# A change to a kernel

A Trainium2 kernel in Tile. Each change is traced through the code before it is run; then its result is given, and at the end why.

## The inputs

From the reference program:

~~~python
D_MODEL = 1024
BATCH = 1
SEQ = 256
DEPTH = 2
GRID_W = 64
EPS = 1e-6
NA_HEADS = 8
NA_HEAD_DIM = 64
NA_WIN_R = 8
NA_WIN_C = 16
NA_QCOLS = 16
NA_KCOLS = 2 * NA_WIN_C
GLA_HEADS = 4
GLA_DK = 64
GLA_DV = 128
GLA_GATE_RANK = 16
GLA_GATE_TAU = 16.0
GLA_CHUNK = 64
MLA_HEADS = 4
MLA_Q_RANK = 256
MLA_KV_RANK = 256
MLA_NOPE = 128
MLA_ROPE = 64
MLA_V = 128
MLA_QBLOCK = 128
ROPE_THETA = 10000.0
D_FF = 2816
N_BRANCH = 3
NA_W = NA_HEADS * NA_HEAD_DIM
GLA_QK_W = GLA_HEADS * GLA_DK
GLA_V_W = GLA_HEADS * GLA_DV
MLA_QK_HEAD = MLA_NOPE + MLA_ROPE
MLA_V_W = MLA_HEADS * MLA_V
IN_SPLITS = (NA_W, NA_W, NA_W,
             GLA_QK_W, GLA_QK_W, GLA_V_W, GLA_V_W, GLA_GATE_RANK, GLA_GATE_RANK,
             MLA_Q_RANK, MLA_KV_RANK, MLA_ROPE,
             N_BRANCH * D_MODEL)
D_IN = 6752
HEAD_DIM = 64
D_MIX = D_MODEL
FOX_HEADS = D_MIX // (4 * HEAD_DIM)
FOX_WIDTH = FOX_HEADS * HEAD_DIM
CONV_CH = D_MIX // 4
CONV_TAPS = 31
NSA_HEADS = D_MIX // (2 * HEAD_DIM)
def setup_inputs(seed=0):
    out = dict(first_inputs(seed))
    for name, value in second_inputs(seed + 1).items():
        if name != "x":
            out[name + "_2"] = value
    return out
def setup_inputs(seed=0):
    import zlib
    import numpy as np
    out = dict(_drawn_inputs(seed))
    spreads = {}
    factors = {'na_q_norm': 7.321,
     'na_k_norm': 7.357,
     'na_rpb': 3.915,
     'gla_gf_bias': 3.577,
     'gla_gb_bias': 3.606,
     'mla_cq_norm': 8.0,
     'mla_ckv_norm': 8.0,
     'mla_q_norm': 8.0,
     'mla_k_norm': 8.0,
     'norm_g_2': 6.583,
     'conv_b_2': 6.529,
     'conv_ln_g_2': 8.0,
     'conv_ln_b_2': 8.0,
     'cmp_pe_k_2': 8.0,
     'cmp_pe_v_2': 4.428,
     'final_g_2': 7.493,
     'gla_gb_up': 2.815}
    for name, (base, spread) in spreads.items():
        noise = np.random.default_rng([zlib.crc32(name.encode()), seed]).standard_normal(out[name].shape)
        drawn = base * np.exp(spread * noise) if base else spread * noise
        out[name] = jnp.asarray(drawn.astype(out[name].dtype))
    for name, factor in factors.items():
        out[name] = (out[name] * factor).astype(out[name].dtype)
    return out
~~~

## The kernel

This version passes the check below. Parts that the changes do not touch are left out, as marked.

~~~python
from contextlib import ExitStack
import numpy as np
import concourse.bass as bass
import concourse.tile as tile
from concourse import mybir
from concourse.masks import make_identity
F32 = mybir.dt.float32
F32R = mybir.dt.float32r
BF16 = mybir.dt.bfloat16
U32 = mybir.dt.uint32
AF = mybir.ActivationFunctionType
OP = mybir.AluOpType
AX = mybir.AxisListType
P = 128
T = 256
D = 1024
KD = 8
FF = 2816
NF = 22
W2CUT = ((0, 7), (7, 7), (14, 8))
EPS = 1e-6
NEG = -1e30
SPARE = 128
STREAM, LOAD = ((0, 0),), ((16, 112), (80, 112))
BIG = 3e38
UNITS = "a0 a1 a2 a3 f0 b0 f1 b1 b2 b3".split()
class Pack:
    def __init__(self):
        self.at, self.parts, self.n = {}, [], 0
    def add(self, name, a):
        a = np.asarray(a, np.float32).reshape(P, -1)
        self.at[name] = (self.n, self.n + a.shape[1])
        self.parts.append(a)
        self.n += a.shape[1]
    def array(self):
        return np.concatenate(self.parts, 1)
def chunks(v):
    return np.asarray(v).reshape(-1, P).T
def rows(v):
    v = np.asarray(v).reshape(1, -1)
    return np.broadcast_to(v, (P, v.shape[1]))
def constants():
    c = Pack()
    i = np.arange(P)
    same = (i[:, None] // 64) == (i[None, :] // 64)
# ... lines 46 to 57 left out
    def cs(half, theta, expo):
        inv = (theta ** (-expo)).astype(np.float32)
        ang = t.astype(np.float32)[:, None] * inv[None, :]
        ang = ang.astype(np.float64)
        f = lambda a: a.astype(np.float32).reshape(2, P, half).transpose(1, 0, 2)
        return f(np.cos(ang)), f(np.sin(ang))
# ... lines 64 to 71 left out
    e[:30] = np.tile(16 * np.arange(15) + 31, 2)
    at = lambda a: a.transpose(1, 0, 2).reshape(T, 16)[e]
# ... lines 74 to 82 left out
def constants_2():
    c = Pack()
    i, h, t = np.arange(P), np.arange(4), np.arange(T)
    bd = np.broadcast_to((i[:, None] // 32 == h)[:, :, None], (P, 4, 64))
    c.add("bd", np.where(bd, 1.0, 0.0))
    tri = np.stack([((tb * P + i)[:, None] <= t[None, :]) for tb in range(2)], 1)
    c.add("cumT", np.where(tri, -1.0, 0.0))
    return c.array()
def masks_u32():
    i = np.arange(P)
    same = (i[:, None] // 64) == (i[None, :] // 64)
    r, q = i[:, None], i[None, :]
    return np.concatenate([same & (r <= q), same & (r > q)], 1).astype(np.uint32)
def lay(I):
    I = {k: np.asarray(v) for k, v in I.items()}
    A = {}
# ... lines 99 to 107 left out
    def aform(w, per):
        n = w.shape[1]
        return w.reshape(KD // per, per, P, n).transpose(0, 2, 1, 3).reshape(KD // per, P, per * n)
    def bform(w, per):
        k, m = w.shape[0] // P, w.shape[1] // P
        return w.reshape(k, P, m // per, per, P).transpose(2, 1, 3, 0, 4).reshape(m // per, P, per * k * P)
    def quarters(w):
        return w.reshape(2, 4, P, 4, 2, P).transpose(0, 3, 2, 4, 1, 5).reshape(2, 4, P, 1024)
    mA, mM, uq, ukv, mG, mB, mO, p1, up, rpb = ([] for _ in range(10))
    for l in range(2):
# ... lines 118 to 120 left out
        mA.append(np.stack([aform(x, 2) for x in (col(9, 10), col(1), col(0), col(2), col(3, 4), col(5), col(6))]))
# ... lines 122 to 134 left out
        p.add("naq", np.tile(I["na_q_norm"][l], 2))
        p.add("nak", np.tile(I["na_k_norm"][l], 2))
# ... lines 137 to 194 left out
def fl(a):
    n = len(a.shape)
    return a if n == 2 else a.rearrange("p a b -> p (a b)" if n == 3 else "p a b c -> p (a b c)")
def cut(a, n):
    return a.rearrange("p (n d) -> p n d", n=n)
def wide(a, n):
    return a.unsqueeze(2).broadcast_to([a.shape[0], a.shape[1], n])
def over(a, n):
    return a.unsqueeze(1).broadcast_to([a.shape[0], n, a.shape[1]])
def tok(tb):
    return slice(tb * P, (tb + 1) * P)
class Kernel:
    LOOK = 2
    def __init__(s, es, tc, i, names):
        s.tc, s.nc, s.i, s.names = tc, tc.nc, i, names
        s.V, s.A, s.G, s.T = tc.nc.vector, tc.nc.scalar, tc.nc.gpsimd, tc.nc.tensor
        s.cp = es.enter_context(tc.tile_pool(name="cp", bufs=1))
        s.wp = es.enter_context(tc.tile_pool(name="wp", bufs=2))
        s.kp = es.enter_context(tc.tile_pool(name="kp", bufs=2))
        s.pd = es.enter_context(tc.tile_pool(name="pd", bufs=3, space=bass.MemoryType.PSUM))
        s.pa = es.enter_context(tc.tile_pool(name="pa", bufs=5, space=bass.MemoryType.PSUM))
        s.tasks, s.now, s.todo, s.there = [], 0, [], set()
    def C(s, name, shape, dt=F32):
        return s.cp.tile(shape, dt, tag=name, name=name)
    def W(s, tag, shape, dt=F32, bufs=2):
        return s.kp.tile(shape, dt, tag=tag, name=tag, bufs=bufs)
    def K2(s, name, shape, dt=F32):
        return s.kp.tile(shape, dt, tag="k2", name=name, bufs=12)
    def B4(s, name, shape, dt=F32):
        return s.kp.tile(shape, dt, tag="b4", name=name, bufs=13)
    def M2(s, name, shape, dt=F32):
        return s.kp.tile(shape, dt, tag="m2", name=name, bufs=5)
    def D(s):
        return s.pd.tile([P, 512], F32, tag="d", name="pd")
    def S(s):
        return s.pa.tile([P, 512], F32, tag="a", name="pa")
    def Y(s):
        return s.B4("yh", [P, 4, T], F32R), s.B4("yl", [P, 4, T], F32R)
    def stream(s, slabs):
        s.slabs, s.loaded, s.ready, s.pos, s.nslab = slabs, [], [], 0, 0
    def fetch(s, between=(None,), q=None):
# ... lines 236 to 239 left out
        raw = s.wp.tile([P, 1024], F32, tag="raw", name="raw", bufs=5)
        w = cols // len(between)
        for j, f in enumerate(between):
            a = slice(j * w, (j + 1) * w)
            (q or s.nc.sync).dma_start(raw[:, a], src[:, a])
            if f:
                f()
        s.loaded.append((raw, cols, gain, places))
    def convert(s, n=1):
        if not s.loaded:
            return
        raw, cols, gain, places = s.loaded.pop(0)
        H, L = (s.wp.tile([P, 1024 + SPARE], F32R, tag=n, name=n, bufs=3)[:, o:o + 1024] for n, o in zip("HL", places[s.nslab % len(places)]))
# ... lines 253 to 255 left out
        def high(g, a):
            s.A.activation(H[:, a], raw[:, a], AF.Copy, **({} if g is None else {"scale": g}))
        def low(g, a):
            if g is None:
                s.V.tensor_tensor(L[:, a], raw[:, a], H[:, a].bitcast(F32), OP.subtract)
            else:
                s.V.scalar_tensor_tensor(L[:, a], raw[:, a], g, H[:, a].bitcast(F32), OP.mult, OP.subtract)
        parts = [(g, slice(j * w, (j + 1) * w)) for j, g in enumerate(gs)]
        if n > 1:
            s.todo += [lambda f=f, p=p: f(*p) for p in parts for f in (high, low)]
# ... lines 266 to 268 left out
    def flush(s):
        while s.todo:
            s.todo.pop(0)()
    def start(s, g, load):
# ... lines 273 to 288 left out
        def squares():
            q = [s.K2("sq", [P, 512]) for _ in range(4)]
            s.ss = s.W("ss", [P, 512], bufs=1)
            for j in range(4):
                s.A.activation(q[j], fl(s.xT[:, 2 * j:2 * j + 2]), AF.Square)
                yield 1
            for a, b in ((0, 1), (2, 3), (0, 2)):
                s.G.tensor_tensor(q[a], q[a], q[b], OP.add)
            s.G.tensor_tensor(s.ss[:, :T], q[0][:, :T], q[0][:, T:], OP.add)
        s.spawn(squares())
    def take(s, ahead=True):
        s.flush()
        r = s.ready.pop(0)
        if ahead:
            s.ahead()
        return r
    def ahead(s):
        s.fetch()
        s.convert()
    def spawn(s, gen, delay=2):
        t = [s.now + delay, gen]
        s.tasks.append(t)
        return t
    def tick(s):
        s.now += 1
        if s.todo:
            s.todo.pop(0)()
        for t in list(s.tasks):
            if t[0] <= s.now and t in s.tasks:
                s.step(t)
    def step(s, t):
        d = next(t[1], None)
        if d is None:
            s.tasks.remove(t)
        else:
            t[0] = s.now + d
    def begin(s, gen):
        t = s.spawn(gen)
        s.step(t)
        return t
    def until(s, *names):
        while not s.there.issuperset(names):
            yield 1
    def busy(s, ts):
        return any(t in s.tasks for t in ts)
    def need(s, ts):
        while s.busy(ts):
            s.tick()
    def mm3(s, out, lh, ll, rh, rl, start, stop):
        s.T.matmul(out, lh, rh, start=start, stop=False)
        s.T.matmul(out, lh, rl, start=False, stop=False)
        s.T.matmul(out, ll, rh, start=False, stop=stop)
    def split(s, h, l, src):
        s.A.activation(h, src, AF.Copy)
        s.V.tensor_tensor(l, src, h.bitcast(F32), OP.subtract)
    def rs(s, out, ss, n):
        s.G.tensor_scalar(out, ss, 1.0 / n, EPS, OP.mult, OP.add)
        s.G.tensor_tensor(out, out, s.mhalf[:, : out.shape[-1]], OP.pow)
    def trans(s, src, n, out=None):
        pt = s.S() if out is None else out
        for c in range(n):
            s.T.transpose(pt[:, tok(c)], src[:, tok(c)], s.ident)
        return pt
    def xn(s, k, g, sq=True):
        s.A.activation(s.xh[:, k], s.xT[:, k], AF.Copy, scale=g[:, k:k + 1])
        s.V.scalar_tensor_tensor(s.xl[:, k], s.xT[:, k], g[:, k:k + 1], s.xh[:, k].bitcast(F32), OP.mult, OP.subtract)
        if sq:
            s.xss(k)
    def xss(s, k):
        if k % 2 == 0:
            return
        if k == 1:
            s.ss = s.W("ss", [P, 512], bufs=1)
        q = s.ss if k == 1 else s.W("sq", [P, 512], bufs=1)
        s.A.activation(q, fl(s.xT[:, k - 1:k + 1]), AF.Square)
        if k > 1:
            s.G.tensor_tensor(s.ss, s.ss, q, OP.add)
        if k == 7:
            s.G.tensor_tensor(s.ss[:, :T], s.ss[:, :T], s.ss[:, T:], OP.add)
    def stats(s, delay=4):
        m, rb = s.m, s.rb = s.W("m", [P, 2]), s.W("rb", [P, T])
        def run():
            p = s.S()
            for tb in range(2):
                s.T.matmul(p[:, tb:tb + 1], s.ss[:, tok(tb)], s.ones[:, :1], start=True, stop=True)
            yield 1
            ms = s.W("ms", [P, 2])
# ... lines 376 to 384 left out
            for tb in range(2):
                s.T.matmul(p[:, tok(tb)], s.ones, dg[:, tb], start=True, stop=True)
            yield 1
            s.A.activation(rb, p[:, :T], AF.Copy)
# ... lines 389 to 391 left out
    def group(s, cols, per, evac):
        ps = [s.D(), s.D()]
        for k0 in range(0, KD, per):
            H, L = s.take()
            for tb in range(2):
                o, t = ps[tb][:, :cols], tok(tb)
                for kk in range(per):
                    k, c = k0 + kk, slice(kk * cols, (kk + 1) * cols)
                    s.T.matmul(o, s.xh[:, k, t], H[:, c], start=(k == 0), stop=False)
                    s.T.matmul(o, s.xh[:, k, t], L[:, c], start=False, stop=False)
# ... lines 402 to 404 left out
                if k == KD - 1 and not tb:
                    ev = s.begin(evac(ps))
        return ev
    def col(s, out, nk, xh, xl, slab=None, at=0):
        H, L = slab or s.take()
        for k in range(nk):
            a = slice((at * nk + k) * P, (at * nk + k + 1) * P)
            s.mm3(out, H[:, a], L[:, a], xh(k), xl(k), k == 0, k == nk - 1)
            if k % 4 == 3:
                s.tick()
# ... lines 415 to 431 left out
        ps = [s.D(), s.D(), s.D(), s.S()]
# ... lines 433 to 454 left out
    def after(s, f, a, b):
        def run():
            yield 1
            f(a)
            f(b)
        s.begin(run())
    def ffn(s, nextg, delay=5, late=True, early=4):
        s.stats(delay)
# ... lines 463 to 465 left out
        def gated(f, p):
            while s.busy([s.stat]) or s.now < s.gate:
                yield 1
            s.gate = s.now + 2
            t = s.K2("t256", [P, T])
            s.V.tensor_tensor(t, p[:, :T], s.rb, OP.mult)
            u = s.K2("u256", [P, T])
            s.A.activation(u, t, AF.Silu)
            yield 1
            w = s.K2("w256", [P, T])
            s.V.tensor_tensor(w, p[:, T:], u, OP.mult)
            yield from s.split_late(gh[f // 4][:, f % 4], gl[f // 4][:, f % 4], w)
        for f in range(NF):
            s.begin(gated(f, s.col2(late and f == 0, s.S() if f < early else None)))
        for m in range(KD):
            p = s.D()
            for k0, n in W2CUT:
                H, L = s.take()
                for kk in range(n):
                    k, a = k0 + kk, slice(kk * P, (kk + 1) * P)
                    s.mm3(p[:, :T], H[:, a], L[:, a], gh[k // 4][:, k % 4], gl[k // 4][:, k % 4], k == 0, k == NF - 1)
                    if kk in (3, n - 1):
# ... lines 488 to 514 left out
    def na_k(s, l):
        gk = s.W("nag", [P, 1])
        s.V.tensor_scalar(gk, s.p1("naq"), s.p1("nak"), 0.125, OP.mult, OP.mult)
        def g(tb, pt):
            if tb:
                s.V.tensor_scalar(s.kT[:, :, tok(tb)], pt, gk, None, OP.mult)
            else:
                s.A.activation(s.kT[:, :, tok(tb)], pt, AF.Copy, scale=gk)
        return s.group(512, 2, s.na_norm(g))
    def na_q(s, l):
        s.na_qT = s.B4("na_qT", [P, 4, T])
        def g(tb, pt):
            s.A.activation(s.na_qT[:, :, tok(tb)], pt, AF.Copy)
        return s.group(512, 2, s.na_norm(g))
    def scaled(s, dst, name):
        def ev(ps):
            for tb in range(2):
                s.A.activation(dst[:, tb], ps[tb], AF.Copy, scale=s.m[:, tb:tb + 1])
                yield 2
            s.there.add(name)
        return ev
    def na_bias(s, l, pair):
        bias = s.W("nab", [P, 768]).rearrange("p (h r c) -> p h r c", h=2, r=6)
        s.nc.gpsimd.dma_start(bias.rearrange("p h r c -> p (h r c)"), s.i["rpb"][l, pair])
        for h in range(2):
            s.G.tensor_tensor(bias[:, h], bias[:, h], over(s.c("window"), 6), OP.add)
        return bias
    def heads_t(s, Ps):
        pts = []
        for h in range(2):
            pt = s.S()
            for kb in range(2):
                for tb in range(2):
                    s.T.transpose(pt[:, tok(2 * kb + tb)], Ps[tb][:, h, tok(kb)], s.ident)
            pts.append(pt)
        return pts
    def evac_t(s, pts, w=512, long=False):
        if long:
            b = s.B4("ptl", [P, 2, 512])
            ts = [b[:, 0], b[:, 1]]
        else:
            ts = [s.K2("pt", [P, 512]) for _ in range(2)]
        s.A.activation(ts[0][:, :w], pts[0][:, :w], AF.Copy)
        s.V.tensor_copy(ts[1][:, :w], pts[1][:, :w])
        return ts
    def scores(s, q, k, ws=(T, T), start=True):
        ps = [s.S(), s.S()]
        out = [[ps[h][:, tb * ws[0]:tb * ws[0] + ws[tb]] for h in range(2)] for tb in range(2)]
        for tb in range(2):
            for h in range(2):
                r = slice(h * 64, (h + 1) * 64)
                s.T.matmul(out[tb][h], q[r, tok(tb)], k[r, :ws[tb]], start=start or tb == 0, stop=start)
        return ps, out
    def na_pair(s, l, pair, bias, y):
        ps = s.scores(s.na_qT[:, pair], s.kT[:, pair])[1]
# ... lines 570 to 574 left out
        PT = s.evac_t(pts)
# ... lines 576 to 583 left out
    def weights(s, ps, ws, bias, gates=None, act=False):
        es, scs, st = [], [], s.W("st", [P, 8], bufs=5)
        for tb in range(2):
# ... lines 587 to 592 left out
        for tb in range(2):
# ... lines 594 to 601 left out
    def normalise(s, es, st, ws, gates=None, act=False):
        s.V.reciprocal(st[:, 4:8], st[:, 4:8])
        if gates is not None:
            s.V.tensor_tensor(cut(st[:, 4:8], 2), cut(st[:, 4:8], 2), gates, OP.mult)
        yield 1
        for tb in range(2):
            for h in range(2):
                e, r = es[tb][:, h, :ws[tb]], st[:, 4 + 2 * tb + h:5 + 2 * tb + h]
                if act or h == 0:
                    s.A.activation(e, e, AF.Copy, scale=r)
                else:
                    s.V.tensor_scalar(e, e, r, None, OP.mult)
    def plain_weights(s, ps):
        es, st = [], s.W("st", [P, 8], bufs=5)
        for h in range(2):
            s.V.tensor_reduce(cut(st[:, :4], 2)[:, :, h], cut(ps[h], 2), AX.X, OP.max, negate=True)
        yield 1
        for tb in range(2):
            e = s.K2("pe", [P, 2, T])
            for h in range(2):
                j = 2 * tb + h
                s.A.activation(e[:, h], cut(ps[h], 2)[:, tb], AF.Exp, bias=st[:, j:j + 1], accum_out=st[:, 4 + j:5 + j])
            es.append(e)
        yield 3
        yield from s.normalise(es, st, (T, T))
        return es
    def mla_c(s, l):
        s.cTh, s.cTl = s.B4("cTh", [P, 4, T], F32R), s.B4("cTl", [P, 4, T], F32R)
        def ev(ps):
            z, sq = ([s.K2(a, [P, 512]) for _ in range(2)] for a in ("z", "sq"))
            ss, r = s.W("ss16", [P, 16]), s.W("r16", [P, 16])
            for tb in range(2):
                s.A.activation(z[tb], ps[tb], AF.Copy, scale=s.m[:, tb:tb + 1])
                for j in range(2):
                    a = slice(j * T, (j + 1) * T)
                    s.A.activation(sq[tb][:, a], z[tb][:, a], AF.Square, accum_out=ss[:, 2 * tb + j:2 * tb + j + 1])
                yield 2
            s.rs(r[:, :4], ss[:, :4], T)
            yield 1
            for tb in range(2):
                s.V.tensor_tensor(cut(z[tb], 2), cut(z[tb], 2), wide(r[:, 2 * tb:2 * tb + 2], T), OP.mult)
            yield 1
            pt = [s.trans(z[tb], 4) for tb in range(2)]
            yield 3
            for tb in range(2):
                s.split(s.cTh[:, :, tok(tb)], s.cTl[:, :, tok(tb)], cut(pt[tb], 4))
        return s.group(512, 2, ev)
    def misc(s, l):
        p = s.D()
        s.col(p[:, :T], KD, lambda k: s.xh[:, k], lambda k: s.xl[:, k])
        s.misc_sb = s.W("misc", [P, T], bufs=1)
        s.V.tensor_tensor(s.misc_sb, p[:, :T], s.rb, OP.mult)
    def rope(s, e, out, x, n, C, Sn, tb):
        t, u = s.K2("rot", [P, 4, 64]), s.K2("rot2", [P, 4, 64])
        e.tensor_tensor(t[:, :n], x, over(C[:, tb], n), OP.mult)
        e.tensor_tensor(u[:, :n, 0:32], x[:, :, 32:64], over(Sn[:, tb, 0:32], n), OP.mult)
        e.tensor_tensor(u[:, :n, 32:64], x[:, :, 0:32], over(Sn[:, tb, 32:64], n), OP.mult)
        e.tensor_tensor(out, t[:, :n], u[:, :n], OP.add)
    def mla_tables(s, l):
        co, si = cut(s.c("cos1"), 2), cut(s.c("sin1"), 2)
        sc = 192.0 ** -0.5
        s.tab = {}
        for nm in ("k", "q"):
            g = s.p1("m%sr" % nm)
            if nm == "k":
                g2 = s.W("mkr2", [P, 64], bufs=1)
                s.G.tensor_scalar(g2, g, sc, None, OP.mult)
                g = g2
            C, Sn = s.W("tabC" + nm, [P, 2, 64], bufs=1), s.W("tabS" + nm, [P, 2, 64], bufs=1)
            lo, hi = slice(0, 32), slice(32, 64)
            s.G.tensor_tensor(C[:, :, lo], co, over(g[:, lo], 2), OP.mult)
            s.G.tensor_tensor(C[:, :, hi], co, over(g[:, hi], 2), OP.mult)
            s.G.tensor_tensor(Sn[:, :, lo], si, over(g[:, hi], 2), OP.mult)
            s.G.tensor_scalar(Sn[:, :, lo], Sn[:, :, lo], -1.0, None, OP.mult)
            s.G.tensor_tensor(Sn[:, :, hi], si, over(g[:, lo], 2), OP.mult)
            s.tab[nm] = (C, Sn)
        s.mgk = s.W("mgk", [P, 1])
        s.V.tensor_scalar(s.mgk, s.p1("mq"), s.p1("mk"), sc, OP.mult, OP.mult)
    def mla_kr(s, l):
        s.mla_tables(l)
        s.krs, s.kro = s.W("krs", [P, 2]), s.W("kro", [P, 2, 64], bufs=1)
        pk = s.S()
        for tb in range(2):
            s.T.transpose(pk[:, tb * 64:(tb + 1) * 64], s.misc_sb[64:128, tok(tb)], s.ident[64:128, 64:128])
        yield 2
        kr = s.W("kr", [P, 2, 64], bufs=1)
        s.A.activation(fl(kr), pk[:, :P], AF.Copy)
        for tb in range(2):
            sr = s.K2("sr", [P, 64])
            s.A.activation(sr, kr[:, tb], AF.Square, accum_out=s.krs[:, tb:tb + 1])
            s.rope(s.G, s.kro[:, tb:tb + 1], kr[:, tb:tb + 1], 1, *s.tab["k"], tb)
    def mla_up(s, l):
        s.qnT, s.knT = s.B4("qnT", [P, 4, T]), s.B4("knT", [P, 4, T])
        s.qrT = s.M2("qrT", [P, 2, T])
        s.mla_v = s.B4("mla_v", [P, 2, 512])
        r = []
        def up(ps, n, k0):
            H, L = s.take()
            for tb in range(2):
                for k in range(2):
                    c = slice(k * n, (k + 1) * n)
                    s.T.matmul(ps[tb], s.cTh[:, k0 + k, tok(tb)], H[:, c], start=(k == 0), stop=False)
                    s.T.matmul(ps[tb], s.cTh[:, k0 + k, tok(tb)], L[:, c], start=False, stop=False)
                    s.T.matmul(ps[tb], s.cTl[:, k0 + k, tok(tb)], H[:, c], start=False, stop=(k == 1))
                s.tick()
        def r_ev(pr):
            s.A.activation(fl(zr), pr, AF.Copy)
            yield 5
            s.A.activation(fl(sr), fl(zr), AF.Square)
        def q_ev(tb, pn):
            z, sq = s.K2("z", [P, 4, P]), s.K2("sq", [P, 4, P])
            s.A.activation(fl(z), pn, AF.Copy)
            yield 2
            s.A.activation(sq, z, AF.Square)
            yield 2
            ss, r4 = s.W("ss8", [P, 8], bufs=4), s.W("r4", [P, 4], bufs=4)
            s.V.tensor_reduce(ss[:, :4], sq, AX.X, OP.add)
            s.V.tensor_reduce(ss[:, 4:], cut(sr[:, tb], 4), AX.X, OP.add)
            s.V.tensor_tensor(ss[:, :4], ss[:, :4], ss[:, 4:], OP.add)
            s.rs(r4, ss[:, :4], 192)
            z4 = cut(zr[:, tb], 4)
            yield 2
            s.V.tensor_tensor(z4, z4, wide(r4, 64), OP.mult)
            ro = z4
            s.rope(s.V, ro, z4, 4, *s.tab["q"], tb)
            s.V.tensor_tensor(z, z, wide(r4, P), OP.mult)
            yield 5
            pt, pu = s.trans(fl(z), 4), s.trans(fl(ro), 2)
            yield 2
            s.A.activation(s.qnT[:, :, tok(tb)], cut(pt, 4), AF.Copy)
            s.A.activation(s.qrT[:, :, tok(tb)], cut(pu[:, :T], 2), AF.Copy)
        def k_ev(tb, pn):
            z, sq = s.K2("z", [P, 4, P]), s.K2("sq", [P, 4, P])
            s.A.activation(fl(z), pn, AF.Copy)
            yield 3
            s.A.activation(sq, z, AF.Square)
            yield 4
            ss, r4 = s.W("ss8", [P, 8], bufs=4), s.W("r4", [P, 4], bufs=4)
            s.V.tensor_reduce(ss[:, :4], sq, AX.X, OP.add)
            s.V.tensor_scalar(ss[:, :4], ss[:, :4], s.krs[:, tb:tb + 1], None, OP.add)
            s.rs(r4, ss[:, :4], 192)
            ro = s.K2("ro", [P, 4, 64])
            s.G.tensor_tensor(ro, s.kro[:, tb:tb + 1].broadcast_to([P, 4, 64]), wide(r4, 64), OP.mult)
            yield 3
            s.V.tensor_tensor(z, z, wide(r4, P), OP.mult)
            yield 1
            pt, pu = s.trans(fl(z), 4), s.trans(fl(ro), 2)
            yield 3
            s.A.activation(s.knT[:, :, tok(tb)], cut(pt, 4), AF.Copy, scale=s.mgk)
            p3 = cut(pu[:, :T], 2)
            s.V.tensor_copy(s.rT[:, :, tok(tb)], p3)
        zr, sr = s.K2("zr", [P, 2, T]), s.K2("sr", [P, 2, T])
        pr = s.D()
        up([pr[:, :T], pr[:, T:]], 256, 0)
        s.begin(r_ev(pr))
        ps = [s.D(), s.D()]
        up(ps, 512, 0)
        for tb in range(2):
            r.append(s.begin(q_ev(tb, ps[tb])))
        ps = [s.D(), s.D()]
        up(ps, 512, 2)
        for tb in range(2):
            s.V.tensor_copy(s.mla_v[:, tb], ps[tb])
        ps = [s.D(), s.D()]
        up(ps, 512, 2)
        for tb in range(2):
            r.append(s.begin(k_ev(tb, ps[tb])))
        return r
    def mla_pair(s, l, pair, y):
        ps, out = s.scores(s.qrT[:, pair], s.rT[:, pair], start=False)
        for h in range(2):
            hd = 2 * pair + h
            for tb in range(2):
                s.T.matmul(out[tb][h], s.qnT[:, hd, tok(tb)], s.knT[:, hd], start=False, stop=(tb == 1))
        yield 2
        Ps = yield from s.plain_weights(ps)
        yield 2
        pts = s.heads_t(Ps)
        yield 4
        PT = s.evac_t(pts)
        yield 1
        o = s.S()
        for h in range(2):
            for kb in range(2):
                s.T.matmul(o[:, h * T:(h + 1) * T], s.mla_v[:, kb, tok(2 * pair + h)], PT[h][:, kb * T:(kb + 1) * T], start=(kb == 0), stop=(kb == 1))
        yield 2
        a = slice(2 * pair, 2 * pair + 2)
        s.split(fl(y[0][:, a]), fl(y[1][:, a]), o)
    def gla_qk(s, l):
        s.qd, s.kd = s.B4("qd", [P, 2, 4, 2, 64]), s.B4("kd", [P, 2, 4, 2, 64])
        m8 = s.W("m8", [P, 2])
        s.V.tensor_scalar(m8, s.m, 0.125, None, OP.mult)
        def qk(ps):
            for tb in range(2):
                q = ps[tb].rearrange("p (a h d) -> p a h d", a=2, h=4).unsqueeze(3).broadcast_to([P, 2, 4, 2, 64])
                s.A.activation(s.qd[:, tb], q[:, 0], AF.Copy, scale=m8[:, tb:tb + 1])
                s.V.tensor_scalar(s.kd[:, tb], q[:, 1], s.m[:, tb:tb + 1], None, OP.mult)
                yield 2
        s.group(512, 2, qk)
    def gla_vr(s, l):
        s.gv, s.sg = s.B4("gv", [P, 2, 512]), s.B4("sg", [P, 2, 512])
        def r(ps):
            z, h = ([s.K2(a, [P, 512]) for _ in range(2)] for a in ("z", "th"))
            for tb in range(2):
                s.A.activation(z[tb], ps[tb], AF.Copy, scale=s.m[:, tb:tb + 1])
                yield 2
            for tb in range(2):
                s.A.activation(h[tb], z[tb], AF.Tanh, scale=0.5)
            yield 2
            for tb in range(2):
                s.V.scalar_tensor_tensor(s.sg[:, tb], h[tb], 1.0, z[tb], OP.add, OP.mult)
        s.group(512, 2, s.scaled(s.gv, "gv"))
        return s.group(512, 2, r)
    def gla_decay(s, l):
        g = s.gdec = s.B4("g", [P, 2, 4, 2, 64])
        gf = g.rearrange("p b h r d -> p b (h r d)")
        ps = [s.S(), s.S()]
        for tb in range(2):
            s.T.matmul(ps[tb], s.misc_sb[:, tok(tb)], s.big[:, :512], start=True, stop=True)
        yield 1
        u, a = ([s.K2(n, [P, 512]) for _ in range(2)] for n in ("u", "a"))
        for tb in range(2):
            s.V.tensor_tensor(u[tb], ps[tb], s.big[:, 512:], OP.add)
            yield 3
            s.V.scalar_tensor_tensor(a[tb], u[tb], -1.0, u[tb], OP.mult, OP.min)
            yield 1
        for tb in range(2):
            s.A.activation(a[tb], a[tb], AF.Exp)
            yield 2
        for tb in range(2):
            s.A.activation(a[tb], a[tb], AF.Ln, bias=s.one)
            yield 2
        for tb in range(2):
            s.V.scalar_tensor_tensor(gf[:, tb], u[tb], 0.0, a[tb], OP.min, OP.subtract)
    def gla(s, l, y, group):
        g = s.gdec
        qe, ke = s.B4("qe", [P, 2, 4, P]), s.B4("ke", [P, 2, 4, P])
        kend = s.B4("kend", [P, 2, 4, 2, 64])
        dec = s.W("dec", [P, 4, 4], bufs=1)
        def decays(tb):
            pb, pe = s.S(), s.S()
            for h in range(4):
                s.T.matmul(pb[0:64, tok(h)], g[:, tb, h, 0], s.c("cumf"), start=True, stop=True)
                s.T.matmul(pb[64:128, tok(h)], g[:, tb, h, 1], s.c("cumb"), start=True, stop=True)
            pe4 = pe.rearrange("p (h r d) -> p h r d", h=4, r=2)
            s.T.matmul(pe4[:, :, 0], s.c("aftf"), g[:, tb, :, 0], start=True, stop=True)
            s.T.matmul(pe4[:, :, 1], s.c("aftb"), g[:, tb, :, 1], start=True, stop=True)
            yield 2
            E, En, ec = (s.K2(n, [P, 512]) for n in ("E", "En", "ec"))
            s.A.activation(E, pb, AF.Exp)
            s.A.activation(En, pb, AF.Exp, scale=-1.0)
            s.A.activation(ec, pe, AF.Exp)
            Et = E.rearrange("p (h c t) -> p h c t", h=4, c=2)
            s.V.tensor_copy(dec[0:64, :, 2 * tb:2 * tb + 2], Et[0:64, :, :, 63])
            s.V.tensor_copy(dec[64:128, :, 2 * tb:2 * tb + 2], Et[64:128, :, :, 0])
            fr = lambda t: t[:, tb].rearrange("p h r d -> p (h r d)")
            s.G.tensor_tensor(fr(kend), fr(s.kd), ec, OP.mult)
            pq, pk = s.trans(fr(s.qd), 4), s.trans(fr(s.kd), 4)
            yield 3
            s.V.tensor_tensor(fl(qe[:, tb]), pq, E, OP.mult)
            s.V.tensor_tensor(fl(ke[:, tb]), pk, En, OP.mult)
        d = []
        for tb in range(2):
            d.append(s.begin(decays(tb)))
            yield 4
        while s.busy(d):
            yield 2
        st = [s.B4("gst", [P, 2, 4, P]) for _ in range(2)]
        S = lambda h: st[h // 2][:, h % 2]
        for x in st:
            s.G.memset(x[0:64, :, 0], 0.0)
            s.G.memset(x[64:128, :, 3], 0.0)
        f, b = slice(0, 64), slice(64, 128)
        def states(hp):
            U = [s.S(), s.S()]
            for h in range(2):
                for c in range(4):
                    half, tb, hh = c % 2, c // 2, 2 * hp + h
                    r = (f, b)[half]
                    s.T.matmul(U[half][:, tok(h * 2 + tb)], kend[r, tb, hh].rearrange("p r d -> p (r d)"), s.gv[r, tb, tok(hh)], start=True, stop=True)
            yield 2
            for h in range(2):
                u = lambda c, r: U[c % 2][r, tok(h * 2 + c // 2)]
                X = S(2 * hp + h)
                dc = lambda r, c: dec[r, 2 * hp + h, c:c + 1]
                s.A.activation(X[f, 1], u(0, f), AF.Copy)
                s.A.activation(X[b, 2], u(3, b), AF.Copy)
                for c in (1, 2):
                    s.V.scalar_tensor_tensor(X[f, c + 1], X[f, c], dc(f, c), u(c, f), OP.mult, OP.add)
                for c in (2, 1):
                    s.V.scalar_tensor_tensor(X[b, c - 1], X[b, c], dc(b, c), u(c, b), OP.mult, OP.add)
        def intra(tb):
            pf, pb = s.S(), s.S()
            for h in range(4):
                s.T.matmul(pf[:, tok(h)], ke[f, tb, h], qe[f, tb, h], start=True, stop=True)
                s.T.matmul(pb[:, tok(h)], ke[b, tb, h], qe[b, tb, h], start=True, stop=True)
            yield 2
            s.V.copy_predicated(s.at[:, tb], over(s.msk[:, :P], 4), cut(pf, 4))
            s.V.copy_predicated(s.at[:, tb], over(s.msk[:, P:], 4), cut(pb, 4))
        d = []
        for x in (states(0), intra(0), states(1), intra(1)):
            d.append(s.begin(x))
            yield 2
        while s.busy(d):
            yield 2
        def result(tb):
            o = s.S()
            for h in range(4):
                s.T.matmul(o[:, tok(h)], s.at[:, tb, h], s.gv[:, tb, tok(h)], start=(h == 0), stop=False)
            for h in range(4):
                for half in range(2):
                    r = (f, b)[half]
                    s.T.matmul(o[r, tok(h)], qe[:, tb, h, r], S(h)[:, 2 * tb + half], start=False, stop=(h == 3))
            yield 2
            sq, t, n = (s.K2(a, [P, 512]) for a in ("sq", "t", "n"))
            s.A.activation(sq, o, AF.Square)
            s.V.tensor_tensor(t, o, s.sg[:, tb], OP.mult)
            yield 2
            ss, r4 = s.W("ss8", [P, 8], bufs=4), s.W("r4", [P, 4], bufs=4)
            s.V.tensor_reduce(ss[:, :4], cut(sq, 4), AX.X, OP.add)
            s.rs(r4, ss[:, :4], 128)
            yield 2
            s.V.tensor_tensor(cut(n, 4), cut(t, 4), wide(r4, P), OP.mult)
            yield 4
            pt = s.trans(n, 4)
            yield 2
            s.split(y[0][:, :, tok(tb)], y[1][:, :, tok(tb)], cut(pt, 4))
        for tb in range(2):
            group.append(s.begin(result(tb)))
            yield 2
    def gates(s):
        p = s.col2()
        h = s.M2("gate", [P, 512])
        z = s.K2("z", [P, 512])
        s.V.tensor_tensor(cut(z, 2), cut(p, 2), over(s.rb, 2), OP.mult)
        s.A.activation(h, z, AF.Tanh, scale=0.5)
        return h
    def branch(s, b, y, tasks):
        for half in range(2):
            gs = [s.gates(), s.gates()]
            s.need(tasks)
            for c2 in range(2):
                p, w = s.D(), s.take()
                for c in range(2):
                    s.col(p[:, c * T:(c + 1) * T], 4, lambda k: y[0][:, k], lambda k: y[1][:, k], w, c)
                mx = s.mixed[half][:, c2 * 512:(c2 + 1) * 512]
                if b == 0:
                    s.V.scalar_tensor_tensor(mx, gs[c2], 1.0, p, OP.add, OP.mult)
                    continue
                t = s.K2("t", [P, 512])
                s.V.scalar_tensor_tensor(t, gs[c2], 1.0, p, OP.add, OP.mult)
                if b == 1:
                    s.G.tensor_tensor(mx, mx, t, OP.add)
                else:
                    s.V.tensor_tensor(mx, mx, t, OP.add)
                    a = slice(2 * c2, 2 * c2 + 2)
                    s.begin(s.split_late(fl(s.mh[half][:, a]), fl(s.ml[half][:, a]), mx))
    def split_late(s, h, l, src):
        yield 1
        s.A.activation(h, src, AF.Copy)
        yield 1
        s.V.tensor_tensor(l, src, h.bitcast(F32), OP.subtract)
    def mix(s, l, nextg):
        s.big = s.W("big", [P, 1024], bufs=1)
        s.nc.gpsimd.dma_start(s.big, s.i["up"][l])
        s.stats()
        tc_ = s.mla_c(l)
        s.misc(l)
        tk = s.spawn(s.mla_kr(l))
        s.na_v = s.B4("na_v", [P, 2, 512])
        s.group(512, 2, s.scaled(s.na_v, "na_v"))
        s.need([tc_, tk])
        up = s.mla_up(l)
        t_g = s.spawn(s.gla_decay(l), 4)
        y_mla, y_na, y_gla = [], [], []
        g_mla, g_na, g_gla = [], [], []
        ready = []
        def launch():
            while s.busy(up):
                yield 2
            yield 2
            y_mla.extend(s.Y())
            for p in range(2):
                g_mla.append(s.begin(s.mla_pair(l, p, y_mla)))
                yield 5
            while "na" not in ready or s.busy(na):
                yield 2
            y_na.extend(s.Y())
            b = s.na_bias(l, 0)
            for p in range(4):
                g_na.append(s.begin(s.na_pair(l, p, b, y_na)))
                if p < 3:
                    b = s.na_bias(l, p + 1)
                yield 4
            while "g" not in ready or s.busy([t_g, t_r]):
                yield 2
            yield 3
            y_gla.extend(s.Y())
            for d in s.gla(l, y_gla, g_gla):
                yield d
        lt = s.spawn(launch())
        na = [s.na_k(l)]
        s.gla_qk(l)
        na.append(s.na_q(l))
        ready.append("na")
        t_r = s.gla_vr(l)
        ready.append("g")
        s.mixed = [s.B4("mixed", [P, 1024]) for _ in range(2)]
        s.branch(0, y_mla, g_mla)
        s.branch(1, y_na, g_na)
        s.mh = [s.B4("mh", [P, 4, T], F32R) for _ in range(2)]
        s.ml = [s.B4("ml", [P, 4, T], F32R) for _ in range(2)]
        s.branch(2, y_gla, Live(lambda: [lt] + g_gla))
        s.out_proj(0.5, nextg, 0)
    def silu2(s, out, name):
        p = s.col2()
        z, h = s.K2("z", [P, 512]), s.K2("th", [P, 512])
        def run():
            s.V.tensor_tensor(cut(z, 2), cut(p, 2), over(s.rb, 2), OP.mult)
            s.A.activation(h, z, AF.Tanh, scale=0.5)
            yield 4
            s.V.scalar_tensor_tensor(out, h, 1.0, z, OP.add, OP.mult)
            s.there.add(name)
        s.there.discard(name)
        return s.begin(run())
    def glu(s, l):
        pa, pb = s.col2(True), s.col2()
        z, h, a = (s.K2(n, [P, 512]) for n in ("z", "th", "a"))
        s.cwh = s.W("cwh", [P, 62], bufs=1)
        s.G.tensor_scalar(s.cwh, s.p2("cw"), 0.5, None, OP.mult)
        def run():
            s.V.tensor_tensor(cut(z, 2), cut(pb, 2), over(s.rb, 2), OP.mult)
            s.A.activation(h, z, AF.Tanh, scale=0.5)
            s.V.tensor_tensor(cut(a, 2), cut(pa, 2), over(s.rb, 2), OP.mult)
            s.V.scalar_tensor_tensor(s.ypad[:, :, 30:], cut(h, 2), 1.0, cut(a, 2), OP.add, OP.mult)
            yield 1
        s.spawn(run(), 1)
    def conv(s, l):
        acc = cut(s.W("nab", [P, 768])[:, :512], 2)
        for j in range(62):
            t, c = j // 2, j % 2
            y, w = s.ypad[:, c, t:t + T], s.cwh[:, c * 31 + t:c * 31 + t + 1]
            if t == 0:
                s.V.tensor_scalar(acc[:, c], y, w, s.p2("cb")[:, c:c + 1], OP.mult, OP.add)
            else:
                s.V.scalar_tensor_tensor(acc[:, c], y, w, acc[:, c], OP.mult, OP.add)
            if j > 46 or j % 2:
                yield 1
        yield 2
        pt = s.D()
        for tb in range(2):
            for c in range(2):
                s.T.transpose(pt[:, tok(2 * tb + c)], acc[:, c, tok(tb)], s.ident)
        yield 3
        yn = s.K2("yn", [P, 512])
        mv, r = s.W("mv", [P, 2, 2]), s.W("lnr", [P, 2])
        bs = s.W("bs", [P, 2, s.nc.vector.BN_STATS_DIM])
        ch = lambda a, j: a[:, j * T:(j + 1) * T]
        for tb in range(2):
            s.V.bn_stats(bs[:, tb], ch(pt, tb))
            s.V.bn_aggr(mv[:, tb], bs[:, tb])
        s.G.tensor_scalar(r, mv[:, :, 1], EPS, None, OP.add)
        s.G.tensor_tensor(r, r, s.mhalf[:, :2], OP.pow)
        yield 1
        for tb in range(2):
            s.V.tensor_scalar(ch(yn, tb), ch(pt, tb), mv[:, tb, 0:1], r[:, tb:tb + 1], OP.subtract, OP.mult)
        yield 2
        pt = s.D()
        for tb in range(2):
            for c in range(2):
                s.T.transpose(pt[:, tok(2 * c + tb)], yn[:, tok(2 * tb + c)], s.ident)
        yield 3
        z, h = s.K2("z", [P, 512]), s.K2("th", [P, 512])
        for c in range(2):
            s.A.activation(ch(z, c), ch(pt, c), AF.Identity, scale=s.p2("lg")[:, c:c + 1], bias=s.p2("lb")[:, c:c + 1])
        s.A.activation(h, z, AF.Tanh, scale=0.5)
        yield 5
        s.V.scalar_tensor_tensor(z, h, 1.0, z, OP.add, OP.mult)
        s.cvh, s.cvl = s.K2("cvh", [P, 2, T], F32R), s.K2("cvl", [P, 2, T], F32R)
        yield from s.split_late(fl(s.cvh), fl(s.cvl), z)
    def conv_out(s, l):
        p, w = s.D(), s.take()
        for c in range(2):
            s.col(p[:, c * T:(c + 1) * T], 2, lambda k: s.cvh[:, k], lambda k: s.cvl[:, k], w, c)
        s.tick()
        y = s.K2("z", [P, 512])
        s.V.scalar_tensor_tensor(y, p, 0.25, fl(s.cg), OP.mult, OP.mult)
        return s.begin(s.split_late(fl(s.mh[1][:, 2:4]), fl(s.ml[1][:, 2:4]), y))
    def rope2(s, x, n, co, si, w=P):
        t, u = s.W("r2t", [P, 8, 16]), s.W("r2u", [P, 8, 16])
        b = lambda a: over(a[:w], n)
        s.G.tensor_tensor(t[:w, :n], x[:, :, 0:16], b(co), OP.mult)
        s.G.tensor_tensor(u[:w, :n, 0:8], x[:, :, 8:16], b(si[:, 0:8]), OP.mult)
        s.G.tensor_tensor(u[:w, :n, 8:16], x[:, :, 0:8], b(si[:, 8:16]), OP.mult)
        s.G.tensor_tensor(x[:, :, 0:16], t[:w, :n], u[:w, :n], OP.add)
    def cs2(s, tb):
        return tuple(s.c(a)[:, tb * 16:(tb + 1) * 16] for a in ("cos2", "sin2"))
    def nsa_k(s, l):
        s.lf, s.gs, u = s.W("lf", [P, 2, 4]), s.W("gs", [P, 2, 24]), s.W("fu", [P, 2, 4])
        def ev(ps):
            ks = []
            yield from s.until("m")
            for tb in range(2):
# ... lines 1105 to 1136 left out
        def ev(ps):
            q = [s.K2("nq", [P, 8, 64]) for _ in range(2)]
            for tb in range(2):
                s.A.activation(fl(q[tb]), ps[tb], AF.Copy, scale=m8[:, tb:tb + 1])
                s.rope2(q[tb], 8, *s.cs2(tb))
                yield 1
            yield 2
            pt = [s.trans(fl(q[tb]), 4) for tb in range(2)]
            yield 1
            for tb in range(2):
                s.A.activation(s.nqT[:, :, tok(tb)], cut(pt[tb], 4), AF.Copy)
        return s.group(512, 2, ev)
    def cmp_in(s, l):
# ... lines 1150 to 1155 left out
        def run():
            while s.busy([s.stat]):
                yield 1
            for g in range(2):
                r = slice(g * 64, (g + 1) * 64)
                for h in range(2):
                    a = slice(16 * h, 16 * h + 240)
                    s.V.tensor_tensor(b[h * 64:(h + 1) * 64, :, g * 240:(g + 1) * 240], p[r, :, a], over(s.rb[r, a], 2), OP.mult)
                    yield 1
        return s.begin(run())
    def cmp_load(s, l):
        s.cwt = []
        for j in range(8):
            s.cwt.append(s.B4("cwt", [P, 4, T]))
            s.nc.sync.dma_start(s.cwt[j].rearrange("p a t -> p (a t)"), s.i["cw"][l, j])
            yield 1 + j % 2
    def cmp_hidden(s, l):
        raw, hid = s.cwt, []
# ... lines 1174 to 1186 left out
        for j in range(2):
            for c in range(2):
                s.T.matmul(p[:, (2 * j + c) * 64:(2 * j + c + 1) * 64], hid[j][:, tok(c)], s.c("fold"), start=True, stop=True)
        yield 2
        hT = s.W("hT", [P, 2, 2, 64], bufs=1)
        s.A.activation(hT.rearrange("p j c n -> p (j c n)"), p[:, :256], AF.Gelu_apprx_tanh)
        yield 3
        w2 = cut(s.big[:, :256], 2)
        hg = hT[:, 1, :, 0:30].rearrange("p c (g n) -> p c g n", g=2)
        for c in range(2):
# ... lines 1197 to 1212 left out
        for g in range(2):
            s.V.tensor_tensor(s.vbd[:, g], over(o[:, g * 64:(g + 1) * 64], 4), cut(s.big[:, 256:512], 4), OP.mult)
        yield 3
        o = s.S()
# ... lines 1217 to 1222 left out
    def cmp_heads(s, tb):
        ps = s.S()
        for pair in range(4):
            s.T.matmul(ps[:, pair * 64:(pair + 1) * 64], s.nqT[:, pair, tok(tb)], s.kcz[:, pair // 2], start=True, stop=True)
        yield 2
        c = lambda nm: over(cut(s.c(nm), 2)[:, tb], 8)
# ... lines 1229 to 1246 left out
    def fox_qk(s, l):
        s.fqT = s.M2("fqT", [P, 2, T])
        p = s.col2()
        s.V.scalar_tensor_tensor(s.fqT, cut(p, 2), 0.125, over(s.rb, 2), OP.mult, OP.mult)
        s.V.tensor_tensor(s.rT, cut(s.col2(), 2), over(s.rb, 2), OP.mult)
    def fox_bias(s, l):
        cum = cut(s.big[:, 512:], 2)
        s.fb0, s.fb1 = s.W("nab", [P, 768])[:, :512].rearrange("p (h t) -> p h t", h=4), s.B4("fb1", [P, 4, T])
        pq = s.S()
        s.T.matmul(pq[:, 0:4], cum[:, 0, 0:P], s.lf[:, 0], start=True, stop=True)
        s.T.matmul(pq[:, 4:8], cum[:, 0, P:T], s.lf[:, 0], start=True, stop=False)
        s.T.matmul(pq[:, 4:8], cum[:, 1, P:T], s.lf[:, 1], start=False, stop=True)
        lb = s.B4("lb", [P, 2, 4, P])
        s.G.tensor_copy(lb, s.lf.unsqueeze(3).broadcast_to([P, 2, 4, P]))
# ... lines 1261 to 1263 left out
        for hp in range(2):
            pc = s.S()
            for h in range(2):
                hh, o = 2 * hp + h, h * T
                s.T.matmul(pc[:, o:o + T], lb[:, 0, hh], cum[:, 0], start=True, stop=False)
                s.T.matmul(pc[:, o + P:o + T], lb[:, 1, hh], cum[:, 1, P:T], start=False, stop=True)
            yield 2
            for h in range(2):
# ... lines 1272 to 1274 left out
    def causal_t(s, es):
        pts = []
        for h in range(2):
            pt = s.S()
            s.T.transpose(pt[:, 0:P], es[0][:, h, 0:P], s.ident)
            s.T.transpose(pt[:, P:T], es[1][:, h, 0:P], s.ident)
            s.T.transpose(pt[:, T:T + P], es[1][:, h, P:T], s.ident)
            pts.append(pt)
        return pts
    def fox_pair(s, l, pair):
        ws = (P, T)
        ps = s.scores(s.fqT[:, pair], s.rT[:, pair], ws)[1]
        yield 1
        es = yield from s.weights(ps, ws, lambda tb, h: (s.fb1 if tb else s.fb0)[:, 2 * pair + h], act=True)
        yield 2
        pts = s.causal_t(es)
# ... lines 1291 to 1303 left out
    def nsa_pair(s, l, pair, br, kept):
        g, ws = pair // 2, (P, T)
        ps = s.scores(s.nqT[:, pair], s.kT[:, 2 * br + g], ws)[1]
        yield 2
        gates = s.gs.rearrange("p b (h n) -> p b h n", n=3)[:, :, 2 * pair:2 * pair + 2, 1 + br]
        es = yield from s.weights(ps, ws, lambda tb, h: s.c("causal")[:, P - tb * P:], gates, True)
        yield 1
        pts = s.causal_t(es)
# ... lines 1312 to 1320 left out
        a = (pair % 2) * P
        s.T.matmul(y[:, :T], s.vbd[:, g].rearrange("p h d -> p (h d)")[:, a:a + P], s.pcT[:, g], start=True, stop=False)
        for b in range(2):
            ts = kept.pop((pair, b))
# ... lines 1325 to 1332 left out
    def hybrid(s, l, nextg):
        s.big = s.W("big", [P, 1024], bufs=1)
        s.nc.gpsimd.dma_start(s.big, s.i["w2"][l])
        s.stats(5)
        s.pc, ready, kept, units = [], [], {}, {}
# ... lines 1338 to 1343 left out
        s.need([ti, t_w])
        t_c = s.begin(s.cmp_hidden(l))
        t_q = s.nsa_q(l)
        s.mh = [s.B4("mh", [P, 4, T], F32R) for _ in range(2)]
        s.ml = [s.B4("ml", [P, 4, T], F32R) for _ in range(2)]
        def launch():
            while s.busy([t_k]):
                yield 1
            b = s.begin(s.fox_bias(l))
            while s.busy([t_q]):
                yield 1
            for u in UNITS:
                pair = int(u[1])
                while u[0] == "f" and ("fox" not in ready or s.busy([b])):
                    yield 1
                units[u] = s.begin(s.fox_pair(l, pair) if u[0] == "f" else s.nsa_pair(l, pair, "ab".index(u[0]), kept))
                yield 3
        def compressed():
            while s.busy([t_q, t_c]):
                yield 1
            for tb in range(2):
                s.pc.append(s.begin(s.cmp_heads(tb)))
                yield 3
        lt = s.spawn(launch())
# ... lines 1368 to 1380 left out
        def done(*us):
            while not all(u in units for u in us) or s.busy([units[u] for u in us]):
                s.tick()
# ... lines 1384 to 1403 left out
        def turn(*ks):
            for k in ks:
                for tb in range(2):
                    s.T.transpose(r[2 * (k // 4) + tb][:, tok(k % 4)], s.xg[k // 4][:, k % 4, tok(tb)], s.ident)
        p = [s.D(), s.S()]
        def total(j, a):
            for tb in range(2):
                s.T.matmul(p[tb][:, :1], a[:, tok(tb)], s.ones[:, :1], start=(j == 0), stop=(j == 3))
# ... lines 1412 to 1419 left out
        for tb in range(2):
# ... lines 1421 to 1431 left out
    def __init__(s, f):
        s.f = f
    def __iter__(s):
        return iter(s.f())
def setup(s):
# ... lines 1437 to 1446 left out
    for _ in range(10):
        s.T.matmul(p[:, :P], s.ones, s.ones, start=True, stop=True)
    s.mhalf = s.C("mhalf", [P, 16])
    nc.gpsimd.memset(s.mhalf, -0.5)
# ... lines 1451 to 1457 left out
    s.at = s.zero[:, :1024].rearrange("p (b h t) -> p b h t", b=2, h=4)
# ... lines 1459 to 1465 left out
def setup_2(s):
    s.ypad, s.hTd = cut(s.zero[:, :572], 2), s.zero[:, 572:].rearrange("p (c g h n) -> p c g h n", c=2, g=2, h=4)
    s.nc.gpsimd.memset(s.zero, 0.0)
def emit(tc, i, out, names):
    with ExitStack() as es:
# ... lines 1471 to 1473 left out
        def col(b, l, n):
            a, e = names["_p%d" % (b + 1)][n]
            return prm[b][l][:, a:e]
        def load(b, l, q=s.nc.gpsimd):
            n = "p%d" % (b + 1)
            prm[b][l] = s.W("prm", [P, max(i["p1"].shape[2], i["p2"].shape[2])])[:, :i[n].shape[2]]
            q.dma_start(prm[b][l], i[n][l])
        slabs = []
        add = lambda src, cols, gain=None, places=LOAD: slabs.append((src, cols, gain, places))
        def ffn_slabs(j):
            for f in range(2 * NF):
                add(i["f13"][j, f], 1024)
            for m in range(KD):
                for k, n in W2CUT:
                    add(i["f2"][j, m][:, k * P:(k + n) * P], n * P)
        for l in range(2):
# ... lines 1490 to 1501 left out
            for b in range(3):
                G = lambda h: [add(i["mG"][l, (2, 0, 1)[b], 4 * h + j], 1024) for j in range(4)]
# ... lines 1504 to 1511 left out
        for l in range(2):
            B = lambda a, b: [add(i["hB"][l, j], 1024) for j in range(a, b)]
# ... lines 1514 to 1517 left out
            A = lambda g: [add(i["hA"][l, g, j], 1024, None, STREAM) for j in range(4)]
# ... lines 1519 to 1552 left out
OUT = (T, D)
def final(r):
    return r.reshape(1, T, D)
def kernel(**inputs):
    import concourse.bacc as bacc
    from concourse.bass_utils import run_bass_kernel_spmd
    A = lay(inputs)
    names = {k: v for k, v in A.items() if k[0] == "_"}
    A = {k: v for k, v in A.items() if k[0] != "_"}
    nc = bacc.Bacc("TRN2", target_bir_lowering=False, num_devices=1)
    dram = lambda n, shape, dt, kind: nc.dram_tensor(n, shape, dt, kind=kind).ap()
# ... lines 1564 to 1570 left out
~~~

## The check

Each version is built for the chip and then run in the instruction-level simulator with its race detector on. The run must end, and the outputs must be finite and agree with the reference within bounds. A version can fail by a data race, a semaphore race, a deadlock, NaN or inf, wrong values, a read of memory that it has not written, or a refusal by the build. The simulator fills memory that was never written with NaN and refuses most reads of bytes that still belong to an earlier tile. Tile gives a tile its slot at its first write; tiles of one tag take their slots in the order in which the code first writes them, while other ready work may be reordered; a deadlock over slots is found when the kernel is built.

## Change 1, to the kernel above

~~~diff
--- before.py
+++ after.py
@@ -816,12 +816,16 @@
         g = s.gdec = s.B4("g", [P, 2, 4, 2, 64])
         gf = g.rearrange("p b h r d -> p b (h r d)")
         ps = [s.S(), s.S()]
-        for tb in range(2):
-            s.T.matmul(ps[tb], s.misc_sb[:, tok(tb)], s.big[:, :512], start=True, stop=True)
+        hrd = lambda a: a.rearrange("p (h r d) -> p h r d", h=4, r=2)
+        for tb in range(2):
+            for r in range(2):
+                k = slice(32 * r, 32 * r + 32)
+                s.T.matmul(cut(ps[r][:, tb * T:(tb + 1) * T], 4), s.misc_sb[k, tok(tb)], hrd(s.big[k, :512])[:, :, r], start=True, stop=True)
         yield 1
         u, a = ([s.K2(n, [P, 512]) for _ in range(2)] for n in ("u", "a"))
         for tb in range(2):
-            s.V.tensor_tensor(u[tb], ps[tb], s.big[:, 512:], OP.add)
+            for r in range(2):
+                s.V.tensor_tensor(hrd(u[tb])[:, :, r], cut(ps[r][:, tb * T:(tb + 1) * T], 4), hrd(s.big[:, 512:])[:, :, r], OP.add)
             yield 3
             s.V.scalar_tensor_tensor(a[tb], u[tb], -1.0, u[tb], OP.mult, OP.min)
             yield 1
@@ -899,9 +903,9 @@
             s.V.copy_predicated(s.at[:, tb], over(s.msk[:, :P], 4), cut(pf, 4))
             s.V.copy_predicated(s.at[:, tb], over(s.msk[:, P:], 4), cut(pb, 4))
         d = []
-        for x in (states(0), intra(0), states(1), intra(1)):
-            d.append(s.begin(x))
-            yield 2
+        for j in range(2):
+            d += [s.begin(states(j)), s.begin(intra(j))]
+            yield 4
         while s.busy(d):
             yield 2
         def result(tb):
~~~

### Trace

**Step 1. The diff in order.**
- Hunk 1a, `gla_decay`: two matmuls with 128 contraction rows, one bank per `tb`, become four with 32 rows. The bank is now `ps[r]`, the columns `tb * T:(tb + 1) * T`, and the operands rows `32r..32r+31` of `misc_sb` and `big`.
- Hunk 1b: each add into `u[tb]` (tag k2, [P, 512]) becomes two adds, one per `r`, reading `ps[r]` and the bias half of `big`.
- Hunk 2, `gla`: the pacing of `states` and `intra` changes. Two starts come together and then `yield 4`, where each start used to be followed by `yield 2`. Tag "a" of `pa` (5 banks) is touched.

**Step 2. Shapes of the four matmuls.** `hrd(s.big[k, :512])` is [32, 4, 2, 64], and `[:, :, r]` leaves [32, 4, 64] with a step of 128 elements between heads. The output `cut(ps[r][:, tb * T:(tb + 1) * T], 4)` is [128, 4, 64], 256 fp32 or 1 KiB, inside one 2 KiB bank. The stationary `misc_sb[k, tok(tb)]` is [32, 128]. Both operands start at partition 0 for r=0 and 32 for r=1, which are legal row-tile starts. The output starts at partition 0. Streamed columns are 256, under 512. The shapes agree for all four pairs.

**Step 3. Row tiles in one bank?** The Trainium skill's PSUM page says that writes from different row tiles must not meet in one bank. The issue order is (tb0,r0)→ps[0], (tb0,r1)→ps[1], (tb1,r0)→ps[0], (tb1,r1)→ps[1]. Row tile 0 writes only `ps[0]` and row tile 1 only `ps[1]`. These are two live tiles of `pa`, each [P, 512] F32 and so one whole bank. The index `ps[r]` closes this. Had the bank stayed `ps[tb]`, it would have collided.

**Step 4. Does the second start=True spoil the first half?** In `ps[0]` the tb=1 matmul clears the written bits of the whole bank, columns 0..255 included. The data stays. No later matmul accumulates there, since all four carry `start=True, stop=True`. Both 256-column halves are therefore whole when read.

**Step 5. Are the adds complete and ordered?** For tb=0, r=0 the add reads `ps[0]` columns 0..255 and writes `u[0]` at h*128+0..63. For r=1 it reads `ps[1]` columns 0..255 and writes h*128+64..127. Together they cover all 512 elements. For tb=1 the reads are columns 256..511 of both banks. The inputs are one PSUM and one SBUF tensor, so the limit of one PSUM tensor input is kept. `scalar_tensor_tensor(a[tb], u[tb], ...)` follows both adds in trace order, and its dependence covers both. The PE write of columns 256..511 precedes the DVE read of columns 0..255 in the trace, and same-bank accesses by two engines within a tensor are serialized. No unordered pair appears.

**Step 6. Slots of u, a and ps.** First writes remain u0, a0, u1, a1 in tag k2, and the count per call is unchanged. `ps` still takes two slots. `ps[0]` now lives until the tb=1 adds, so it is released later than before. Its release needs only DVE adds, whose remaining operands are `big` and the `u` tiles. In k2 the order around `u` is as before. The longer hold delays another S tile but puts no new later tile in front of the release.

**Step 7. Is the algebra the same?** The old sum ran over all 128 rows. The new one takes rows 0..31 for r=0 columns and rows 32..63 for r=1. This is equal only if `up[l]` is zero outside those blocks, with the backward gate rows in 32..63. Rope rows sit at 64..127, as `s.misc_sb[64:128, tok(tb)]` in `mla_kr` shows, so those rows of `up` must already cancel in the passing code. Two ranks of 16 share rows 0..63. Either 0..15 with 32..47, or 0..15 with 16..31, would fit the printed text. The lines of `lay` that place them are left out, so this is not settled. The 64 rows set aside for 32 gate columns fit one aligned quadrant per direction, but also fit plain padding. No printed line contradicts the split.

**Step 8. Who writes the newly sliced bytes?** `s.nc.gpsimd.dma_start(s.big, s.i["up"][l])` fills all 128 rows, and `misc` writes all of `misc_sb` from a full 128-row result. Both are before `gla_decay` is spawned. The name `hrd` is defined above its uses, and `r` and `k` shadow nothing read later.

**Step 9. The pacing, by hand.** `begin` steps a generator to its first yield at once. Old starts were at ticks 0, 2, 4, 6 with the loop leaving at 8. New starts are states(0) and intra(0) at 0, states(1) and intra(1) at 4, leaving at 8. At tick 0 four S tiles are taken: U[0], U[1], pf, pb. Their readers are traced at tick 2. At tick 4 four more are taken, the first going to the fifth bank and the others to released ones, with those readers already traced.

**Step 10. Can slots deadlock here?** U's readers are copies and adds into `st`, whose halves already received the memsets, and into `dec`-scaled updates. pf's and pb's readers are `copy_predicated` into `s.at`, which is a view of `s.zero`. None needs a later S tile. If an `na_pair` task still holds two banks, the fourth tile waits for an evacuation whose inputs were already produced by earlier PE work. No cycle is found.

**Step 11. Data of states and intra when adjacent.** Both read `kend`, `gv`, `ke`, `qe`, complete after `while s.busy(d)` on the decays. In states, half 0 rows write U[0] and half 1 rows U[1]. In intra, `f` rows write pf and `b` rows pb. Four tiles mean four banks, so the adjacent row tiles never share one. `intra(j)` writes `s.at[:, j]`, the same two slices as before. `result` starts only after the second `while s.busy(d)`, so `S(h)` and `s.at` are complete in the trace.

**Step 12. Weighing.** No fault follows from the printed lines. The riskiest new accesses are the two row tiles, and `ps[r]` closes their bank question. What remains is the row placement of the backward gate in `lay`. Were it 16..31, r=1 would keep only the bias, giving finite wrong values. The aligned 32-row slices and the banks split by `r` are consistent with a layout of one quadrant per direction. The forecast is that the version passes, with wrong values as the main alternative.

Verdict before the run: it passes the check (chance of passing: 77 in 100).

### Result

The version deadlocked.

~~~text
DeadlockException: Deadlock detected!
Tile pa_2954 (needed by I-2955, InstMatmult from kernel.py::350) is waiting for a slot of tag 'a' of pool 'pa' (bufs=5); all of that tag's slots are held by pa_2900, pa_2901, pa_2941, pa_2946, pa_2949.
Tile raw_3121 (needed by I-3122, InstDMACopy from kernel.py::244) is waiting for a slot of tag 'raw' (without tag= or offset=, a tile's tag is its name) of pool 'wp' (bufs=5); all of that tag's slots are held by raw_2930, raw_2995, raw_3022, raw_3058, raw_3085.
If the tiles on a line above must be live at the same time, raise bufs= for their tag or give some of them another tag.
  line 1570, in kernel: with tile.TileContext(nc) as tc:
~~~

## Trying a fix

The message shows `pa_2954` waiting at line 350, the transpose in `trans`, with all five "a" banks held. The gaps fit `pt, pu` of both `q_ev` tasks: `pa_2941` with four transposes, `pa_2946` with two, `pa_2949` with four, then `pa_2954`. `pa_2900` and `pa_2901` fit `gla_decay`'s pair. Both `q_ev` reach `trans` in one tick, before their evacuations and before the tb=1 adds, so 2 + 4 = 6 banks meet `bufs=5`. Formerly the tb=0 add freed `ps[0]`: 1 + 4 = 5. Splitting banks by `r` keeps both until after `yield 3`. The full raw tag is likely the stall's consequence. All four adds must precede that yield; this keeps the row-tile banks apart, whereas a sixth "a" bank would exceed PSUM's eight.

~~~diff
--- before.py
+++ after.py
@@ -827,4 +827,5 @@
             for r in range(2):
                 s.V.tensor_tensor(hrd(u[tb])[:, :, r], cut(ps[r][:, tb * T:(tb + 1) * T], 4), hrd(s.big[:, 512:])[:, :, r], OP.add)
+        for tb in range(2):
             yield 3
             s.V.scalar_tensor_tensor(a[tb], u[tb], -1.0, u[tb], OP.mult, OP.min)
~~~

Both `ps` banks now have their last readers in the trace before either `q_ev` transposes, so the four new tiles need four of five banks. The cost is that `u[1]` takes its k2 slot before `a[0]`, a few ticks earlier; the recount stays within twelve, though `na_norm` is left out. The deadlock may also have hidden wrong values, should the backward gate rows of `up` not lie in 32..63. A pass is the likelier outcome. Chance of passing: 77 in 100.

The patched version passed the check.

The run confirms that the stall is gone with the banks by `r` and the new pacing kept; the pacing was not run alone, and the patched version was not run on a chip. The patch cures the fault. "All four adds must precede that yield" is too strong: they need only precede the `q_ev` transposes, so `yield 1` between the pairs should do. The k2 recount guesses at `na_norm`. Given up: `u[1]` holds its slot longer.

## Why change 1 failed

A PSUM tile keeps its bank until its last reader is done, and slots of one tag go out in the order of first writes. The first rule comes from the message's held slots, the second from the check. Before the change `ps[0]` had its last reader in the add before `yield 3`, which protected the crowded tick with no bank to spare. Likely the freeing reads sat behind engine work that needed matmuls queued behind the waiting transpose.

On a chip. The build stops while the instructions are being ordered, so no program exists and nothing reaches a chip.

The trace in hindsight. Step 6 went wrong. It saw that `ps[0]` "is released later than before", then assumed that the hold "puts no new later tile in front of the release". It never listed which tasks take `s.S()` between the adds of `tb` 0 and `tb` 1.

The printed `t_g = s.spawn(s.gla_decay(l), 4)`, the ticks inside `up` and the yields of `q_ev` allow that list. Counted from the return of `mla_up`, the adds fall at ticks 5 and 9 and the four new tiles at tick 7. Adds whose operands are all there can still sit behind other work of their engine.

Steps 9 and 10 did count banks, but only in `gla`, which starts after `gla_decay` has ended (`s.busy([t_g, t_r])`). The patched version keeps that new pacing and passes, so the pacing needed no repair.

Step 3's bank separation stands. The row placement left open in step 7 is kept by the patched version, so it gave no wrong values in this check. Step 12 therefore ranked the wrong risk first, and its "No fault follows from the printed lines" does not hold: the printed ticks show six banks asked of five.

To carry over. When a change regroups PSUM tiles so that one lives until a later `yield`, put every concurrent task on one tick count and add up the tag's live tiles at each tick up to the new last read. A sum above `bufs` is a warning and not yet a deadlock: the build stops only where the reads that would free a slot cannot be ordered before the write that waits for it.
